# A change to a kernel

A Trainium2 kernel in Tile. Each change is traced through the code before it is run; then its result is given, and at the end why.

## The inputs

From the reference program:

~~~python
D_MODEL = 1024
BATCH = 1
SEQ = 512
DEPTH = 2
POOL_WINDOWS = (2, 4, 8, 16)
POOL_GROUPS = len(POOL_WINDOWS)
POOL_GROUP_DIM = D_MODEL // 8
POOL_DIM = POOL_GROUPS * POOL_GROUP_DIM
POOL_WMAX = max(POOL_WINDOWS)
HEAD_DIM = 64
N_Q_HEADS = D_MODEL // 128
N_KV_HEADS = 2
GQA_GROUP = N_Q_HEADS // N_KV_HEADS
ATTN_DIM = N_Q_HEADS * HEAD_DIM
KV_DIM = N_KV_HEADS * HEAD_DIM
WINDOW = 128
BLOCK = 128
ROPE_THETA = 500000.0
ROT_DIM = HEAD_DIM // 4
N_BRANCHES = 2
IN_DIM = POOL_DIM + ATTN_DIM + 2 * KV_DIM + N_BRANCHES * D_MODEL
D_FF = 2816
EPS = 1e-6
kernel_name = "hybrid_pool_swa_macaron"
_drawn_inputs = setup_inputs
def setup_inputs(seed: int = 0) -> dict:
    key = jax.random.key(seed)
    ks = jax.random.split(key, 17)
    f32 = jnp.float32
    def w(k, shape, fan_in):
        return jax.random.normal(k, shape, f32) * (fan_in ** -0.5)
    def gain(k, shape):
        return 1.0 + 0.05 * jax.random.normal(k, shape, f32)
    L = DEPTH
    return {
        "x": jax.random.normal(ks[0], (BATCH, SEQ, D_MODEL), f32),
        "ln_ffn1": gain(ks[1], (L, D_MODEL)),
        "w_ffn1_gu": w(ks[2], (L, D_MODEL, 2 * D_FF), D_MODEL),
        "w_ffn1_down": w(ks[3], (L, D_FF, D_MODEL), D_FF),
        "ln_mix": gain(ks[4], (L, D_MODEL)),
        "w_in": w(ks[5], (L, D_MODEL, IN_DIM), D_MODEL),
        "pool_w": w(ks[6], (L, POOL_GROUPS, POOL_GROUP_DIM, POOL_GROUP_DIM), POOL_GROUP_DIM),
        "pool_scale": 1.0 + 0.1 * jax.random.normal(ks[7], (L, POOL_DIM), f32),
        "w_pool_branch": w(ks[8], (L, POOL_DIM, D_MODEL), POOL_DIM),
        "q_norm": gain(ks[9], (L, HEAD_DIM)),
        "k_norm": gain(ks[10], (L, HEAD_DIM)),
        "sinks": 0.5 * jax.random.normal(ks[11], (L, N_Q_HEADS), f32),
        "w_attn_branch": w(ks[12], (L, ATTN_DIM, D_MODEL), ATTN_DIM),
        "w_out": w(ks[13], (L, D_MODEL, D_MODEL), D_MODEL),
        "ln_ffn2": gain(ks[14], (L, D_MODEL)),
        "w_ffn2_gu": w(ks[15], (L, D_MODEL, 2 * D_FF), D_MODEL),
        "w_ffn2_down": w(ks[16], (L, D_FF, D_MODEL), D_FF),
    }
def setup_inputs(seed=0):
    import zlib
    import numpy as np
    out = dict(_drawn_inputs(seed))
    spreads = {}
    factors = {'q_norm': 8.0, 'k_norm': 8.0, 'sinks': 49.945}
    for name, (base, spread) in spreads.items():
        noise = np.random.default_rng([zlib.crc32(name.encode()), seed]).standard_normal(out[name].shape)
        drawn = base * np.exp(spread * noise) if base else spread * noise
        out[name] = __import__('jax').numpy.asarray(drawn.astype(out[name].dtype))
    for name, factor in factors.items():
        out[name] = (out[name] * factor).astype(out[name].dtype)
    return out
~~~

## The kernel

This version passes the check below.

~~~python
from contextlib import ExitStack
import numpy as np
import concourse.bass as bass
import concourse.tile as tile
from concourse import mybir
from concourse._compat import with_exitstack
F32 = mybir.dt.float32
F32R = mybir.dt.float32r
I32 = mybir.dt.int32
AF = mybir.ActivationFunctionType
ALU = mybir.AluOpType
AX = mybir.AxisListType
PSUM = bass.MemoryType.PSUM
P = 128
L = 2
S = 512
D = 1024
KT = D // P
FF = 2816
HALF = 11
NH = 2
NB = S // P
HQ = 8
HKV = 2
G = 4
HD = 64
ROT = 16
EPS = 1e-6
WIN = (2, 4, 8, 16)
CH = 2048
NEG = -1e30
TB = 6
RING = 20
C_ID = 0
C_LQ = C_ID + P
C_LT = C_LQ + P
C_UT = C_LT + P
C_COS = C_UT + P
C_SIN = C_COS + NB * ROT
C_WC = C_SIN + NB * ROT
C_N = C_WC + 4 * 16
def _consts():
    c = np.zeros((P, C_N), np.float32)
    i = np.arange(P)
    c[:, C_ID:C_ID + P] = np.eye(P)
    c[:, C_LQ:C_LQ + P] = i[None, :] <= i[:, None]
    c[:, C_LT:C_LT + P] = i[:, None] <= i[None, :]
    c[:, C_UT:C_UT + P] = i[:, None] > i[None, :]
    inv = np.float32(500000.0) ** (-np.arange(0, ROT, 2, dtype=np.float32) / np.float32(ROT))
    ang = np.arange(S, dtype=np.float32)[:, None] * inv[None, :].astype(np.float32)
    cos, sin = np.cos(ang).astype(np.float32), np.sin(ang).astype(np.float32)
    cc = np.concatenate([cos, cos], 1).reshape(NB, P, ROT).transpose(1, 0, 2)
    ss = np.concatenate([-sin, sin], 1).reshape(NB, P, ROT).transpose(1, 0, 2)
    c[:, C_COS:C_COS + NB * ROT] = cc.reshape(P, -1)
    c[:, C_SIN:C_SIN + NB * ROT] = ss.reshape(P, -1)
    for g, w in enumerate(WIN):
        t = np.arange(16)
        c[:, C_WC + g * 16:C_WC + (g + 1) * 16] = (w / np.minimum(t + 1, w))[None, :]
    return c
@with_exitstack
def trunk(ctx, tc, xT, consts, vecs, rows, w_gu, w_dn, w_qkv, w_u, w_pool, w_gate, w_br, w_out, out):
    nc = tc.nc
    cp = ctx.enter_context(tc.tile_pool(name="cp", bufs=1))
    wp = ctx.enter_context(tc.tile_pool(name="wp", bufs=2))
    xp = ctx.enter_context(tc.tile_pool(name="xp", bufs=1))
    tp = ctx.enter_context(tc.tile_pool(name="tp", bufs=TB))
    sp = ctx.enter_context(tc.tile_pool(name="sp", bufs=2))
    ps = ctx.enter_context(tc.tile_pool(name="ps", bufs=4, space=PSUM))
    pa = ctx.enter_context(tc.tile_pool(name="pa", bufs=1, space=PSUM))
    cst = cp.tile([P, C_N], F32, name="cst")
    vec = cp.tile([P, L, 3 * KT + 4], F32, name="vec")
    row = cp.tile([P, L, 2 * HD + HQ], F32, name="row")
    ones = cp.tile([P, P], F32, name="ones")
    x = xp.tile([P, KT, S], F32, name="x")
    for k in range(KT):
        eng = nc.sync if k % 2 == 0 else nc.scalar
        eng.dma_start(out=x[:, k, :], in_=xT[k * P:(k + 1) * P, :])
    nc.scalar.dma_start(out=vec, in_=vecs)
    nc.scalar.dma_start(out=cst, in_=consts)
    nc.gpsimd.dma_start(out=row, in_=rows.rearrange("l n -> (l n)").partition_broadcast(P))
    nc.gpsimd.memset(ones, 1.0)
    ident = cst[:, C_ID:C_ID + P]
    def bc(ap, n, where=1):
        return ap.unsqueeze(where).broadcast_to([*ap.shape[:where], n, *ap.shape[where:]])
    plan = []
    for l in range(L):
        for f in range(2):
            if f == 1:
                plan += [("qkv", l, w_qkv[l, i], CH) for i in range(3)]
                plan += [("u", l, w_u[l, i], CH) for i in range(2)]
                plan += [("pool", l, w_pool[l], 4 * P)]
                plan += [("gate", l, w_gate[l, i], CH) for i in range(8)]
                plan += [("br", l, w_br[l, i], CH) for i in range(4)]
                plan += [("out", l, w_out[l, i], CH) for i in range(4)]
            for h in range(NH):
                plan += [("gu", l, w_gu[l, f, h * HALF + i], CH) for i in range(HALF)]
                plan += [("dn", l, w_dn[l, f, h, m], HALF * P) for m in range(KT)]
    ready = []
    at = [0]
    def fetch():
        if len(ready) >= len(plan):
            return
        kind, l, src, n = plan[len(ready)]
        raw = wp.tile([P, CH], F32, name="raw")
        wh = wp.tile([P, CH], F32R, name="wh")
        wl = wp.tile([P, CH], F32R, name="wl")
        nc.sync.dma_start(out=raw[:, :n], in_=src)
        nc.scalar.copy(out=wh[:, :n], in_=raw[:, :n])
        nc.vector.tensor_tensor(out=wl[:, :n], in0=raw[:, :n], in1=wh[:, :n].bitcast(F32), op=ALU.subtract)
        ready.append((kind, wh, wl))
    def chunk(kind):
        while len(ready) < min(at[0] + 3, len(plan)):
            fetch()
        k, wh, wl = ready[at[0]]
        assert k == kind
        at[0] += 1
        return wh, wl
    def gemm(pt, terms):
        n = len(terms)
        for i, (wh, wl, ah, al) in enumerate(terms):
            nc.tensor.matmul(pt, wh, ah, start=i == 0, stop=False)
            nc.tensor.matmul(pt, wh, al, start=False, stop=False)
            nc.tensor.matmul(pt, wl, ah, start=False, stop=i == n - 1)
    def split(hi, lo, src, scale=None):
        if scale is None:
            nc.scalar.copy(out=hi, in_=src)
            nc.vector.tensor_tensor(out=lo, in0=src, in1=hi.bitcast(F32), op=ALU.subtract)
        else:
            nc.scalar.activation(out=hi, in_=src, func=AF.Copy, scale=scale)
            nc.vector.scalar_tensor_tensor(
                out=lo, in0=src, scalar=scale, in1=hi.bitcast(F32), op0=ALU.mult, op1=ALU.subtract
            )
    def rsqrt(y, v):
        t = sp.tile(list(v.shape), F32, name="rs_t%d" % v.shape[1])
        nc.vector.tensor_scalar(
            out=y.bitcast(I32), in0=v.bitcast(I32), scalar1=1, scalar2=None, op0=ALU.logical_shift_right
        )
        nc.vector.tensor_scalar(
            out=y.bitcast(I32), in0=y.bitcast(I32), scalar1=-1.0, scalar2=float(0x5F3759DF),
            op0=ALU.mult, op1=ALU.add,
        )
        for _ in range(4):
            nc.vector.tensor_tensor(out=t, in0=y, in1=y, op=ALU.mult)
            nc.vector.scalar_tensor_tensor(out=t, in0=t, scalar=-0.5, in1=v, op0=ALU.mult, op1=ALU.mult)
            nc.vector.scalar_tensor_tensor(out=y, in0=t, scalar=1.5, in1=y, op0=ALU.add, op1=ALU.mult)
    class Norm:
        def __init__(self, gain):
            self.gain = gain
            self.n = 0
        def add(self, k):
            if self.n == 0:
                self.h = xp.tile([P, KT, S], F32R, name="xgh")
                self.l = xp.tile([P, KT, S], F32R, name="xgl")
                self.acc = xp.tile([P, S], F32, name="ssq")
            split(self.h[:, k, :], self.l[:, k, :], x[:, k, :], scale=self.gain[:, k:k + 1])
            if self.n == 0:
                nc.scalar.activation(out=self.acc, in_=x[:, k, :], func=AF.Square)
            else:
                sq = tp.tile([P, S], F32, name="sq", tag="t")
                nc.scalar.activation(out=sq, in_=x[:, k, :], func=AF.Square)
                nc.vector.tensor_tensor(out=self.acc, in0=self.acc, in1=sq, op=ALU.add)
            self.n += 1
            if self.n == KT:
                self.finish()
        def finish(self):
            pt = pa.tile([P, S], F32, name="pt_tp")
            for b in range(NB):
                nc.tensor.matmul(
                    pt[:, b:b + 1], self.acc[:, b * P:(b + 1) * P], ones[:, 0:1], start=True, stop=True
                )
            v = sp.tile([P, NB], F32, name="rs_v")
            nc.vector.tensor_scalar(
                out=v, in0=pt[:, :NB], scalar1=1.0 / D, scalar2=EPS, op0=ALU.mult, op1=ALU.add
            )
            self.rstd = xp.tile([P, NB], F32, name="rstd")
            rsqrt(self.rstd, v)
            diag = tp.tile([P, NB, P], F32, name="diag", tag="t")
            nc.vector.tensor_tensor(
                out=diag, in0=bc(ident, NB), in1=bc(self.rstd, P, 2), op=ALU.mult
            )
            pr = pa.tile([P, S], F32, name="pt_pv")
            nc.tensor.matmul(pr, ones, diag.rearrange("p b t -> p (b t)"), start=True, stop=True)
            self.R = xp.tile([P, S], F32, name="R")
            nc.scalar.copy(out=self.R, in_=pr)
        def terms(self, wh, wl, base):
            return [
                (wh[:, base + k * P:base + (k + 1) * P], wl[:, base + k * P:base + (k + 1) * P],
                 self.h[:, k, :], self.l[:, k, :])
                for k in range(KT)
            ]
    @with_exitstack
    def ffn(ctx, nm, nxt, last):
        hp = ctx.enter_context(tc.tile_pool(name="hp", bufs=1))
        for h in range(NH):
            hid = []
            for i in range(HALF):
                wh, wl = chunk("gu")
                pg = ps.tile([P, S], F32, name="mm")
                gemm(pg, nm.terms(wh, wl, 0))
                pu = ps.tile([P, S], F32, name="mm")
                gemm(pu, nm.terms(wh, wl, D))
                g = tp.tile([P, S], F32, name="g", tag="t")
                u = tp.tile([P, S], F32, name="u", tag="t")
                nc.vector.tensor_tensor(out=g, in0=pg, in1=nm.R, op=ALU.mult)
                nc.scalar.activation(out=g, in_=g, func=AF.Silu)
                nc.vector.tensor_tensor(out=u, in0=pu, in1=nm.R, op=ALU.mult)
                nc.vector.tensor_tensor(out=u, in0=u, in1=g, op=ALU.mult)
                hh = hp.tile([P, S], F32R, name=f"hh{i}")
                hl = hp.tile([P, S], F32R, name=f"hl{i}")
                split(hh, hl, u)
                hid.append((hh, hl))
            for m in range(KT):
                wh, wl = chunk("dn")
                pd = ps.tile([P, S], F32, name="mm")
                gemm(pd, [
                    (wh[:, i * P:(i + 1) * P], wl[:, i * P:(i + 1) * P], hid[i][0], hid[i][1])
                    for i in range(HALF)
                ])
                nc.vector.scalar_tensor_tensor(
                    out=x[:, m, :], in0=pd, scalar=0.5, in1=x[:, m, :], op0=ALU.mult, op1=ALU.add
                )
                if h == NH - 1:
                    if nxt is not None:
                        nxt.add(m)
                    if last:
                        nc.sync.dma_start(out=out[m * P:(m + 1) * P, :], in_=x[:, m, :])
    @with_exitstack
    def mix(ctx, l, nm, nxt):
        mp = ctx.enter_context(tc.tile_pool(name="mp", bufs=1))
        rp = ctx.enter_context(tc.tile_pool(name="rp", bufs=RING))
        q_gain = row[:, l, 0:HD]
        k_gain = row[:, l, HD:2 * HD]
        sinks = row[:, l, 2 * HD:]
        kv = mp.tile([P, NB, 4, HD], F32, name="kv")
        qs = [rp.tile([P, HQ, HD], F32, name="q", tag="r") for _ in range(NB)]
        for base in (-1, 0, 4):
            wh, wl = chunk("qkv")
            for b in range(NB):
                pt = ps.tile([P, S], F32, name="mm")
                sl = slice(b * P, (b + 1) * P)
                gemm(pt[:, :256], [
                    (nm.h[:, k, sl], nm.l[:, k, sl], wh[:, k * 256:(k + 1) * 256], wl[:, k * 256:(k + 1) * 256])
                    for k in range(KT)
                ])
                nc.scalar.activation(
                    out=(kv[:, b] if base < 0 else qs[b][:, base:base + 4, :]).rearrange("p h d -> p (h d)"),
                    in_=pt[:, :256], func=AF.Copy, scale=nm.rstd[:, b:b + 1],
                )
        qT = mp.tile([P, G, S], F32, name="qT")
        kT = mp.tile([P, S], F32, name="kT")
        for b in range(NB):
            sl = slice(b * P, (b + 1) * P)
            for z, n, gains in ((kv[:, b, 0:2, :], HKV, k_gain), (qs[b], HQ, q_gain)):
                cos = bc(cst[:, C_COS + b * ROT:C_COS + (b + 1) * ROT], n)
                sin = bc(cst[:, C_SIN + b * ROT:C_SIN + (b + 1) * ROT], n)
                sq = tp.tile([P, n, HD], F32, name="hsq", tag="t")
                nc.scalar.activation(out=sq, in_=z, func=AF.Square)
                ss = sp.tile([P, n], F32, name=f"hss{n}")
                nc.vector.tensor_reduce(out=ss, in_=sq, axis=AX.X, op=ALU.add)
                nc.vector.tensor_scalar(out=ss, in0=ss, scalar1=1.0 / HD, scalar2=EPS, op0=ALU.mult, op1=ALU.add)
                rs = sp.tile([P, n], F32, name=f"hrs{n}")
                rsqrt(rs, ss)
                nc.vector.tensor_tensor(out=z, in0=z, in1=bc(rs, HD, 2), op=ALU.mult)
                nc.vector.tensor_tensor(out=z, in0=z, in1=bc(gains, n), op=ALU.mult)
                ra = sp.tile([P, n, ROT], F32, name=f"ra{n}")
                rb = sp.tile([P, n, ROT], F32, name=f"rb{n}")
                nc.vector.tensor_tensor(out=ra, in0=z[:, :, 0:ROT], in1=cos, op=ALU.mult)
                nc.vector.tensor_tensor(out=rb[:, :, 0:8], in0=z[:, :, 8:16], in1=sin[:, :, 0:8], op=ALU.mult)
                nc.vector.tensor_tensor(out=rb[:, :, 8:16], in0=z[:, :, 0:8], in1=sin[:, :, 8:16], op=ALU.mult)
                nc.vector.tensor_tensor(out=z[:, :, 0:ROT], in0=ra, in1=rb, op=ALU.add)
                pt = pa.tile([P, S], F32, name="pt_tp")
                for j in range(n // 2):
                    nc.tensor.transpose(
                        pt[:, j * P:(j + 1) * P], z[:, 2 * j:2 * j + 2, :].rearrange("p h d -> p (h d)"), ident
                    )
                if n == HQ:
                    nc.scalar.copy(out=qT[:, :, sl], in_=pt.rearrange("p (j t) -> p j t", j=G))
                else:
                    nc.scalar.copy(out=kT[:, sl], in_=pt[:, :P])
        us = [rp.tile([P, S], F32, name="u", tag="r") for _ in WIN]
        for i in range(2):
            wh, wl = chunk("u")
            for j in range(2):
                pt = ps.tile([P, S], F32, name="mm")
                gemm(pt, nm.terms(wh, wl, j * D))
                nc.vector.tensor_tensor(out=us[2 * i + j], in0=pt, in1=nm.R, op=ALU.mult)
        wph, wpl = chunk("pool")
        ph = mp.tile([P, 4, S], F32R, name="ph")
        pl = mp.tile([P, 4, S], F32R, name="pl")
        def pool(g):
            w = WIN[g]
            cur = us[g]
            step = 1
            while step < w:
                nx = tp.tile([P, S], F32, name="win", tag="t")
                nc.vector.tensor_copy(out=nx[:, :step], in_=cur[:, :step])
                nc.vector.tensor_tensor(out=nx[:, step:], in0=cur[:, step:], in1=cur[:, :S - step], op=ALU.add)
                cur, step = nx, step * 2
            nc.vector.tensor_tensor(
                out=cur[:, 0:16], in0=cur[:, 0:16], in1=cst[:, C_WC + g * 16:C_WC + (g + 1) * 16], op=ALU.mult
            )
            d = tp.tile([P, S], F32, name="d", tag="t")
            nc.vector.scalar_tensor_tensor(
                out=d, in0=cur, scalar=1.0 / w, in1=us[g], op0=ALU.mult, op1=ALU.subtract
            )
            dh = tp.tile([P, S], F32R, name="dh", tag="t")
            dl = tp.tile([P, S], F32R, name="dl", tag="t")
            split(dh, dl, d)
            pt = ps.tile([P, S], F32, name="mm")
            gemm(pt, [(wph[:, g * P:(g + 1) * P], wpl[:, g * P:(g + 1) * P], dh, dl)])
            split(ph[:, g, :], pl[:, g, :], pt, scale=vec[:, l, 3 * KT + g:3 * KT + g + 1])
        ah = mp.tile([P, G, S], F32R, name="ah")
        al = mp.tile([P, G, S], F32R, name="al")
        nsink = sp.tile([P, HQ], F32, name="nsink")
        nc.vector.tensor_scalar(out=nsink, in0=sinks, scalar1=-1.0, scalar2=None, op0=ALU.mult)
        state = {}
        def attend_scores(b, h):
            pr = slice(h * HD, (h + 1) * HD)
            sc = pa.tile([P, G, 2 * P], F32, name="sc")
            lo = b * P - P if b else 0
            for j in range(G):
                nc.tensor.matmul(
                    sc[:, j, (0 if b else P):], qT[pr, j, b * P:(b + 1) * P], kT[pr, lo:(b + 1) * P],
                    start=True, stop=True,
                )
            s = tp.tile([P, G, P], F32, name="s", tag="t")
            if b:
                nc.scalar.copy(out=s, in_=sc[:, :, 0:P])
            else:
                nc.gpsimd.memset(s, NEG)
            nc.vector.copy_predicated(
                out=s, mask=bc(cst[:, C_LQ:C_LQ + P].bitcast(I32), G), data=sc[:, :, P:]
            )
            hs = slice(h * G, (h + 1) * G)
            m = sp.tile([P, G], F32, name="m")
            nc.vector.tensor_reduce(out=m, in_=s, axis=AX.X, op=ALU.max)
            nm_ = sp.tile([P, G], F32, name="nm")
            nc.vector.scalar_tensor_tensor(
                out=nm_, in0=m, scalar=-0.125, in1=nsink[:, hs], op0=ALU.mult, op1=ALU.min
            )
            den = sp.tile([P, G], F32, name="den")
            for j in range(G):
                nc.scalar.activation(
                    out=s[:, j, :], in_=s[:, j, :], func=AF.Exp, bias=nm_[:, j:j + 1], scale=0.125,
                    accum_out=den[:, j:j + 1],
                )
            es = sp.tile([P, G], F32, name="es")
            nc.vector.tensor_tensor(out=es, in0=nm_, in1=sinks[:, hs], op=ALU.add)
            nc.scalar.activation(out=es, in_=es, func=AF.Exp)
            nc.vector.tensor_tensor(out=den, in0=den, in1=es, op=ALU.add)
            nc.vector.reciprocal(out=den, in_=den)
            nc.vector.tensor_tensor(out=s, in0=s, in1=bc(den, P, 2), op=ALU.mult)
            state[b, h] = s
        def attend_values(b):
            pv = pa.tile([P, S], F32, name="pt_pv")
            for h in range(HKV):
                s = state.pop((b, h))
                pr = slice(h * HD, (h + 1) * HD)
                pt = pa.tile([P, S], F32, name="pt_tp")
                for j in range(G):
                    nc.tensor.transpose(pt[:, j * P:(j + 1) * P], s[:, j, :], ident)
                ptv = pt.rearrange("p (j t) -> p j t", j=G)
                p1 = tp.tile([P, G, P], F32, name="p1", tag="t")
                nc.vector.tensor_tensor(out=p1, in0=ptv, in1=bc(cst[:, C_LT:C_LT + P], G), op=ALU.mult)
                if b:
                    p0 = tp.tile([P, G, P], F32, name="p0", tag="t")
                    nc.vector.tensor_tensor(out=p0, in0=ptv, in1=bc(cst[:, C_UT:C_UT + P], G), op=ALU.mult)
                    nc.tensor.matmul(
                        pv[pr, :], kv[:, b - 1, 2 + h, :], p0.rearrange("p j t -> p (j t)"), start=True, stop=False
                    )
                nc.tensor.matmul(
                    pv[pr, :], kv[:, b, 2 + h, :], p1.rearrange("p j t -> p (j t)"), start=b == 0, stop=True
                )
            sl = slice(b * P, (b + 1) * P)
            split(ah[:, :, sl], al[:, :, sl], pv.rearrange("p (j t) -> p j t", j=G))
        z = []
        for i in range(8):
            wh, wl = chunk("gate")
            for j in range(2):
                pt = ps.tile([P, S], F32, name="mm")
                gemm(pt, nm.terms(wh, wl, j * D))
                z.append(rp.tile([P, S], F32, name="z", tag="r"))
                nc.vector.tensor_tensor(out=z[-1], in0=pt, in1=nm.R, op=ALU.mult)
            if i < 4:
                pool(i)
            b = i // 2
            attend_scores(b, i % 2)
            if i % 2:
                attend_values(b)
        y = []
        for i in range(4):
            wh, wl = chunk("br")
            for j in range(4):
                nc.scalar.activation(out=z[4 * i + j], in_=z[4 * i + j], func=AF.Sigmoid)
            for j in range(2):
                m = 2 * i + j
                pt0 = ps.tile([P, S], F32, name="mm")
                pt1 = ps.tile([P, S], F32, name="mm")
                for which, (pt, th, tl) in enumerate(((pt0, ph, pl), (pt1, ah, al))):
                    base = (j * 2 + which) * 4 * P
                    gemm(pt, [
                        (wh[:, base + k * P:base + (k + 1) * P], wl[:, base + k * P:base + (k + 1) * P],
                         th[:, k, :], tl[:, k, :])
                        for k in range(4)
                    ])
                t0 = tp.tile([P, S], F32, name="g", tag="t")
                t1 = tp.tile([P, S], F32, name="u", tag="t")
                nc.vector.tensor_tensor(out=t0, in0=pt0, in1=z[2 * m], op=ALU.mult)
                nc.vector.tensor_tensor(out=t1, in0=pt1, in1=z[2 * m + 1], op=ALU.mult)
                nc.vector.tensor_tensor(out=t1, in0=t1, in1=t0, op=ALU.add)
                y.append((rp.tile([P, S], F32R, name="yh", tag="r"), rp.tile([P, S], F32R, name="yl", tag="r")))
                split(*y[-1], t1)
        for i in range(4):
            wh, wl = chunk("out")
            for j in range(2):
                m = 2 * i + j
                pt = ps.tile([P, S], F32, name="mm")
                gemm(pt, [
                    (wh[:, j * D + k * P:j * D + (k + 1) * P], wl[:, j * D + k * P:j * D + (k + 1) * P],
                     *y[k])
                    for k in range(KT)
                ])
                nc.vector.tensor_tensor(out=x[:, m, :], in0=pt, in1=x[:, m, :], op=ALU.add)
                nxt.add(m)
    gain = lambda l, i: vec[:, l, i * KT:(i + 1) * KT]
    nm = Norm(gain(0, 0))
    for k in range(KT):
        nm.add(k)
    for l in range(L):
        nxt = Norm(gain(l, 1))
        ffn(nm, nxt, False)
        nm, nxt = nxt, Norm(gain(l, 2))
        mix(l, nm, nxt)
        nm, nxt = nxt, (Norm(gain(l + 1, 0)) if l + 1 < L else None)
        ffn(nm, nxt, l + 1 == L)
        nm = nxt
def _tiles(w):
    k, f = w.shape
    return w.reshape(k // P, P, f // P, P).transpose(2, 1, 0, 3)
def _pack(i):
    f32 = lambda a: np.asarray(a, dtype=np.float32)
    i = {k: f32(v) for k, v in i.items()}
    g = {}
    g["xT"] = np.ascontiguousarray(i["x"][0].T)
    g["consts"] = _consts()
    col = lambda v: v.reshape(-1, P).T
    g["vecs"] = np.ascontiguousarray(np.stack([
        np.concatenate([col(i["ln_ffn1"][l]), col(i["ln_mix"][l]), col(i["ln_ffn2"][l]), col(i["pool_scale"][l])], 1)
        for l in range(L)], 1))
    g["rows"] = np.stack([
        np.concatenate([i["q_norm"][l], i["k_norm"][l], i["sinks"][l]])
        for l in range(L)])
    gu, dn = [], []
    for l in range(L):
        for f in ("ffn1", "ffn2"):
            w = _tiles(i[f"w_{f}_gu"][l])
            n = FF // P
            gu.append(np.stack([w[:n], w[n:]], 2).reshape(n, P, CH))
            d = _tiles(i[f"w_{f}_down"][l])
            dn.append(d.reshape(KT, P, NH, HALF * P).transpose(2, 0, 1, 3))
    g["w_gu"] = np.stack(gu).reshape(L, 2, FF // P, P, CH)
    g["w_dn"] = np.stack(dn).reshape(L, 2, NH, KT, P, HALF * P)
    qkv, u, gate, br, wo = [], [], [], [], []
    for l in range(L):
        w = i["w_in"][l]
        wu, wq, wkv, wg = w[:, :512], w[:, 512:1024], w[:, 1024:1280], w[:, 1280:]
        wq = wq.reshape(D, HKV, G, HD).transpose(0, 2, 1, 3).reshape(D, 512)
        qkv.append(np.stack([
            a.reshape(KT, P, 256).transpose(1, 0, 2).reshape(P, CH) for a in (wkv, wq[:, :256], wq[:, 256:])]))
        u.append(_tiles(wu).reshape(2, 2, P, D).transpose(0, 2, 1, 3).reshape(2, P, CH))
        t = _tiles(wg).reshape(2, KT, P, D)
        gate.append(t.transpose(1, 2, 0, 3).reshape(KT, P, CH))
        a = _tiles(i["w_pool_branch"][l]).reshape(KT, P, 512)
        b = i["w_attn_branch"][l].reshape(HKV, G, HD, D).transpose(1, 0, 2, 3).reshape(512, D)
        b = _tiles(b).reshape(KT, P, 512)
        t = np.stack([a, b], 2).reshape(4, 2, P, 2 * 512)
        br.append(t.transpose(0, 2, 1, 3).reshape(4, P, CH))
        t = _tiles(i["w_out"][l]).reshape(4, 2, P, D)
        wo.append(t.transpose(0, 2, 1, 3).reshape(4, P, CH))
    g["w_qkv"], g["w_u"], g["w_gate"] = np.stack(qkv), np.stack(u), np.stack(gate)
    g["w_pool"] = i["pool_w"].transpose(0, 2, 1, 3).reshape(L, P, 4 * P)
    g["w_br"], g["w_out"] = np.stack(br), np.stack(wo)
    return {k: np.ascontiguousarray(v) for k, v in g.items()}
_ORDER = ["xT", "consts", "vecs", "rows", "w_gu", "w_dn", "w_qkv", "w_u", "w_pool", "w_gate", "w_br", "w_out"]
def kernel(**inputs):
    import concourse.bacc as bacc
    from concourse.bass_utils import run_bass_kernel_spmd
    arrays = _pack(inputs)
    nc = bacc.Bacc("TRN2", target_bir_lowering=False, num_devices=1)
    args = [
        nc.dram_tensor(f"in_{n}", arrays[n].shape, mybir.dt.from_np(arrays[n].dtype), kind="ExternalInput").ap()
        for n in _ORDER
    ]
    out = nc.dram_tensor("out_xT", (D, S), F32, kind="ExternalOutput").ap()
    with tile.TileContext(nc) as tc:
        trunk(tc, *args, out)
    r = run_bass_kernel_spmd(nc, [{f"in_{n}": arrays[n] for n in _ORDER}], core_ids=[0])
    return np.ascontiguousarray(r.results[0]["out_xT"].T)[None]
~~~

## The check

Each version is built for the chip and then run in the instruction-level simulator with its race detector on. The run must end, and the outputs must be finite and agree with the reference within bounds. A version can fail by a data race, a semaphore race, a deadlock, NaN or inf, wrong values, a read of memory that it has not written, or a refusal by the build. The simulator fills memory that was never written with NaN and refuses most reads of bytes that still belong to an earlier tile. Tile gives a tile its slot at its first write; tiles of one tag take their slots in the order in which the code first writes them, while other ready work may be reordered; a deadlock over slots is found when the kernel is built.

## Change 1, to the kernel above

~~~diff
--- before.py
+++ after.py
@@ -31,6 +31,7 @@
 NEG = -1e30
 TB = 6
 RING = 20
+ATT = ((0,), (1,), (2,), (3,), (4,), (5,), (6, 7), ())
 C_ID = 0
 C_LQ = C_ID + P
 C_LT = C_LQ + P
@@ -72,11 +73,7 @@
     row = cp.tile([P, L, 2 * HD + HQ], F32, name="row")
     ones = cp.tile([P, P], F32, name="ones")
     x = xp.tile([P, KT, S], F32, name="x")
-    for k in range(KT):
-        eng = nc.sync if k % 2 == 0 else nc.scalar
-        eng.dma_start(out=x[:, k, :], in_=xT[k * P:(k + 1) * P, :])
     nc.scalar.dma_start(out=vec, in_=vecs)
-    nc.scalar.dma_start(out=cst, in_=consts)
     nc.gpsimd.dma_start(out=row, in_=rows.rearrange("l n -> (l n)").partition_broadcast(P))
     nc.gpsimd.memset(ones, 1.0)
     ident = cst[:, C_ID:C_ID + P]
@@ -104,6 +101,23 @@
         raw = wp.tile([P, CH], F32, name="raw")
         wh = wp.tile([P, CH], F32R, name="wh")
         wl = wp.tile([P, CH], F32R, name="wl")
+        if not ready:
+            cut = lambda t, p: t.rearrange("p (j k f) -> p j k f", j=2, k=KT)[:, :, 2 * p:2 * p + 2, :]
+            for p in range(KT // 2):
+                for k in (2 * p, 2 * p + 1):
+                    nc.sync.dma_start(out=x[:, k, :], in_=xT[k * P:(k + 1) * P, :])
+                    if k % 2 == 0:
+                        nc.sync.dma_start(out=cut(raw, p), in_=cut(src, p))
+            nc.scalar.dma_start(out=cst, in_=consts)
+            for p in range(KT // 2):
+                for k in (2 * p, 2 * p + 1):
+                    first.split(k)
+                    if k % 2 == 0:
+                        split(cut(wh, p), cut(wl, p), cut(raw, p))
+            for k in range(KT):
+                first.square(k)
+            ready.append((kind, wh, wl))
+            return
         nc.sync.dma_start(out=raw[:, :n], in_=src)
         nc.scalar.copy(out=wh[:, :n], in_=raw[:, :n])
         nc.vector.tensor_tensor(out=wl[:, :n], in0=raw[:, :n], in1=wh[:, :n].bitcast(F32), op=ALU.subtract)
@@ -115,12 +129,17 @@
         assert k == kind
         at[0] += 1
         return wh, wl
+    def term(pt, i, n, wh, wl, ah, al):
+        nc.tensor.matmul(pt, wh, ah, start=i == 0, stop=False)
+        nc.tensor.matmul(pt, wh, al, start=False, stop=False)
+        nc.tensor.matmul(pt, wl, ah, start=False, stop=i == n - 1)
     def gemm(pt, terms):
-        n = len(terms)
-        for i, (wh, wl, ah, al) in enumerate(terms):
-            nc.tensor.matmul(pt, wh, ah, start=i == 0, stop=False)
-            nc.tensor.matmul(pt, wh, al, start=False, stop=False)
-            nc.tensor.matmul(pt, wl, ah, start=False, stop=i == n - 1)
+        for i, t in enumerate(terms):
+            term(pt, i, len(terms), *t)
+    def gemm2(p0, t0, p1, t1):
+        for i, (a, b) in enumerate(zip(t0, t1)):
+            term(p0, i, len(t0), *a)
+            term(p1, i, len(t1), *b)
     def split(hi, lo, src, scale=None):
         if scale is None:
             nc.scalar.copy(out=hi, in_=src)
@@ -148,11 +167,15 @@
             self.gain = gain
             self.n = 0
         def add(self, k):
-            if self.n == 0:
+            self.split(k)
+            self.square(k)
+        def split(self, k):
+            if k == 0:
                 self.h = xp.tile([P, KT, S], F32R, name="xgh")
                 self.l = xp.tile([P, KT, S], F32R, name="xgl")
                 self.acc = xp.tile([P, S], F32, name="ssq")
             split(self.h[:, k, :], self.l[:, k, :], x[:, k, :], scale=self.gain[:, k:k + 1])
+        def square(self, k):
             if self.n == 0:
                 nc.scalar.activation(out=self.acc, in_=x[:, k, :], func=AF.Square)
             else:
@@ -196,9 +219,8 @@
             for i in range(HALF):
                 wh, wl = chunk("gu")
                 pg = ps.tile([P, S], F32, name="mm")
-                gemm(pg, nm.terms(wh, wl, 0))
                 pu = ps.tile([P, S], F32, name="mm")
-                gemm(pu, nm.terms(wh, wl, D))
+                gemm2(pg, nm.terms(wh, wl, 0), pu, nm.terms(wh, wl, D))
                 g = tp.tile([P, S], F32, name="g", tag="t")
                 u = tp.tile([P, S], F32, name="u", tag="t")
                 nc.vector.tensor_tensor(out=g, in0=pg, in1=nm.R, op=ALU.mult)
@@ -383,10 +405,10 @@
                 nc.vector.tensor_tensor(out=z[-1], in0=pt, in1=nm.R, op=ALU.mult)
             if i < 4:
                 pool(i)
-            b = i // 2
-            attend_scores(b, i % 2)
-            if i % 2:
-                attend_values(b)
+            for n in ATT[i]:
+                attend_scores(n // 2, n % 2)
+                if n % 2:
+                    attend_values(n // 2)
         y = []
         for i in range(4):
             wh, wl = chunk("br")
@@ -423,9 +445,7 @@
                 nc.vector.tensor_tensor(out=x[:, m, :], in0=pt, in1=x[:, m, :], op=ALU.add)
                 nxt.add(m)
     gain = lambda l, i: vec[:, l, i * KT:(i + 1) * KT]
-    nm = Norm(gain(0, 0))
-    for k in range(KT):
-        nm.add(k)
+    nm = first = Norm(gain(0, 0))
     for l in range(L):
         nxt = Norm(gain(l, 1))
         ffn(nm, nxt, False)
@@ -492,7 +512,7 @@
         for n in _ORDER
     ]
     out = nc.dram_tensor("out_xT", (D, S), F32, kind="ExternalOutput").ap()
-    with tile.TileContext(nc) as tc:
+    with tile.TileContext(nc, schedule_with_timeline_sim=True) as tc:
         trunk(tc, *args, out)
     r = run_bass_kernel_spmd(nc, [{f"in_{n}": arrays[n] for n in _ORDER}], core_ids=[0])
     return np.ascontiguousarray(r.results[0]["out_xT"].T)[None]
~~~

### Trace

1. The hunks, in order.
 - `ATT` is a schedule table for the attention calls.
 - The prologue loses the eight `x` loads and the `cst` load.
 - `fetch` gains a first-call branch. It touches `x`, `cst`, the first `raw`/`wh`/`wl`, and the `xgh`, `xgl`, `ssq`, tag `t` tiles.
 - `term` is factored out of `gemm`, and `gemm2` interleaves two accumulations into two `mm` tiles.
 - `Norm.add` becomes `split` plus `square`.
 - `ffn` uses `gemm2`, with `pg` and `pu` both created first.
 - `mix` runs its attention from `ATT`.
 - The first norm loop is removed and `first` is bound.
 - `TileContext` gets `schedule_with_timeline_sim=True`.

2. Moved loads: who writes `x` and `cst` before the first read? `ident = cst[:, C_ID:C_ID + P]` only forms a view. The first caller is `ffn(nm, nxt, False)`, whose first `chunk("gu")` finds `ready` empty and calls `fetch`. That issues `x[:, k, :]` for k = 0,1 (p=0), then 2,3, 4,5 and 6,7, so all eight slices are loaded. `cst` follows. `first.split(k)` reads `x` and `vec`, and `vec` is still loaded in the prologue. The first reader of `cst` is `diag` in `finish`, reached from the eighth `first.square(k)`, after the `cst` load in the code. Each read therefore has an earlier write recorded, and Tile supplies the wait.

3. Names. `first` is a local of `trunk`, bound by `nm = first = Norm(gain(0, 0))` before the loop that calls `ffn`, so the closure in `fetch` resolves. Inside the class, the method `split` calls bare `split(self.h[:, k, :], ...)`. A class body's names are not visible from its methods, so this is `trunk`'s four-argument function and does not recurse. `first.split(k)` reaches the method. Names are sound.

4. Coverage of the first weights. `cut` views 2048 columns as j=2, k=8, f=128 and takes `2 * p:2 * p + 2`. Trip p=0 covers columns 0..255 and 1024..1279. p=1 covers 256..511 and 1280..1535. p=3 ends with 768..1023 and 1792..2047. The inner test `k % 2 == 0` makes it one DMA and one split per p. The union is all 2048 columns of `raw`, `wh` and `wl`. `nm.terms(wh, wl, 0)` and `nm.terms(wh, wl, D)` read columns 0..1023 and 1024..2047, all written. The first plan entry is `gu` with n = CH, so no shorter chunk takes this path.

5. Is `[128, 2, 2, 128]` legal? The three free steps are 1024, 128, 1, and the last two merge into a 256-element run. Dim 0 still steps one row, and the Trainium skill says later dims are element steps along the partition, which these are. The Trainium skill also names three 3-D patterns as the two-tensor VectorE layout; three free dims beside the channel count fit that, and two after merging. `wh` and `wl` are float32r outputs of ScalarE and VectorE, the same dtypes and engines as on the ordinary path, in SBUF. DMA moves 1 KiB runs, few per engine. No objection stands.

6. Norm state. `split(0)` allocates `h`, `l`, `acc`. `square(0)` sees `self.n == 0` and writes `acc`; squares 1..7 add a `sq`; `self.n` becomes 8 and `finish` runs once. Later norms call `add(k)` from k=0, so allocation and the `acc` write match as well. The one-slot `xgh` is retaken by `nxt.add(m)` only in the `dn` loop of the last half, after every `gu` matmul reading the old one.

7. Could the first fetch stall over slots? `chunk` requests three chunks while `wp` has two slots. The third `wh` waits for readers of the first: gemm2 of chunk 0. Those matmuls need `first`'s `h` and `l`, the first `wh`/`wl` and two `mm` banks. All are produced earlier in code, none behind chunk 2's `wh`. Tag `t` sees seven `sq`, then `diag`, then `g`, `u`; each `sq` is freed by its add, and `diag` by its matmul. Other ready work may pass the blocked copy, so no cycle appears.

8. gemm2 in PSUM. `pg` and `pu` are `[128, 512]` float32, 2 KiB each: one bank apiece, from four `mm` banks. With `pt_tp` 1, `pt_pv` 1 and `sc` 2 (4 KiB), the sum is 8. Trip i=0 runs three matmuls into `pg` with start first, then three into `pu` with its own start. Does the second start clear the first group's bits? The zero region is the one bank written, so no. Trip 7 sets stop in each. Per bank, the terms are in the old order and values are unchanged. The next HALF trip takes the other two banks and the one after waits for `g`/`u` evacuation, which depends on `R`, finished independently of these banks.

9. `ATT`: n runs 0..5 at i=0..5, then 6 and 7 at i=6, then none. Every pair is covered, and `attend_values(3)` pops `(3,0)` and `(3,1)`. Worst tag `t` use there: two `s`, then `p1`, `p0`, `p1`, `p0`, six tiles on six slots, with earlier ones freed by PE matmuls. During pools i<4 the sequence is the old one: at i=3 `s` for n=2 is live while four `nx` pass, each freed by its successor. `ah`/`al` are complete before `br`. Tag `r` order is untouched: 16 `z` plus 4 `u`, with `qs` released by the transposes.

10. The scheduling flag. What `schedule_with_timeline_sim` does is not printed, and the Trainium skill does not say. It bears on order and timing; dependencies and slots remain Tile's. It leaves some uncertainty over slot deadlock, though step 7 found no cycle in the dependencies.

11. Weighing. The riskiest new access is the piecewise read of the first `wh`/`wl`, closed by `cut(wh, p), cut(wl, p), cut(raw, p)` over four p covering all columns. Next is the interleaved accumulation, closed by separate `mm` banks. No fault is found, so the forecast is a pass, with residual doubt on the flag.

Verdict before the run: it passes the check (chance of passing: 88 in 100).

### Result

The version passed the check.

## Why change 1 passed

A near version deadlocked:

~~~text
DeadlockException: Deadlock detected!
Tile wh_179 (needed by I-182, InstTensorCopy from kernel.py::108) is waiting for a slot of tag 'wh' (without tag= or offset=, a tile's tag is its name) of pool 'wp' (bufs=2); all of that tag's slots are held by wh_167, wh_173.
If the tiles on a line above must be live at the same time, raise bufs= for their tag or give some of them another tag.
  line 495, in kernel: with tile.TileContext(nc, linearize=True) as tc:
~~~

From that version to this one (the hunks that bear on the fault; 6 others are left out):

~~~diff
--- before.py
+++ after.py
@@ -105,4 +102,21 @@
         wh = wp.tile([P, CH], F32R, name="wh")
         wl = wp.tile([P, CH], F32R, name="wl")
+        if not ready:
+            cut = lambda t, p: t.rearrange("p (j k f) -> p j k f", j=2, k=KT)[:, :, 2 * p:2 * p + 2, :]
+            for p in range(KT // 2):
+                for k in (2 * p, 2 * p + 1):
+                    nc.sync.dma_start(out=x[:, k, :], in_=xT[k * P:(k + 1) * P, :])
+                    if k % 2 == 0:
+                        nc.sync.dma_start(out=cut(raw, p), in_=cut(src, p))
+            nc.scalar.dma_start(out=cst, in_=consts)
+            for p in range(KT // 2):
+                for k in (2 * p, 2 * p + 1):
+                    first.split(k)
+                    if k % 2 == 0:
+                        split(cut(wh, p), cut(wl, p), cut(raw, p))
+            for k in range(KT):
+                first.square(k)
+            ready.append((kind, wh, wl))
+            return
         nc.sync.dma_start(out=raw[:, :n], in_=src)
         nc.scalar.copy(out=wh[:, :n], in_=raw[:, :n])
@@ -197,7 +220,6 @@
                 wh, wl = chunk("gu")
                 pg = ps.tile([P, S], F32, name="mm")
-                gemm(pg, nm.terms(wh, wl, 0))
                 pu = ps.tile([P, S], F32, name="mm")
-                gemm(pu, nm.terms(wh, wl, D))
+                gemm2(pg, nm.terms(wh, wl, 0), pu, nm.terms(wh, wl, D))
                 g = tp.tile([P, S], F32, name="g", tag="t")
                 u = tp.tile([P, S], F32, name="u", tag="t")
@@ -493,5 +513,5 @@
     ]
     out = nc.dram_tensor("out_xT", (D, S), F32, kind="ExternalOutput").ap()
-    with tile.TileContext(nc, linearize=True) as tc:
+    with tile.TileContext(nc, schedule_with_timeline_sim=True) as tc:
         trunk(tc, *args, out)
     r = run_bass_kernel_spmd(nc, [{f"in_{n}": arrays[n] for n in _ORDER}], core_ids=[0])
~~~

The place most likely to break is the prefetch. `while len(ready) < min(at[0] + 3, len(plan)):` asks for three chunks, while `wp` has `bufs=2`. The third `wh` can only take the slot of the first, whose last readers are the matmuls written after that third `fetch`.

The near version shows the failure. Its message has `wh_179` waiting for a slot held by `wh_167` and `wh_173`, needed by I-182, an InstTensorCopy, likely `nc.scalar.copy(out=wh[:, :n], in_=raw[:, :n])` for the third chunk. It was built with `linearize=True`. The name and the result suggest that instructions kept their written order, so the matmuls that would free `wh_167` sat behind the blocked copy.

This version is built with `tile.TileContext(nc, schedule_with_timeline_sim=True)`, without `linearize=True`. Tile may then place the ready `gemm2` matmuls of chunk 0 first. Those need `first`'s `h` and `l` and the first `wh` and `wl`, all written ahead of the third chunk. The rule comes from the check's statement that other ready work may be reordered, and from the message. The original kernel had the same three-ahead fetch and was protected by plain `tile.TileContext(nc)`.

On a chip. No chip run of this version is shown, and a pass in the simulator leaves that open.

The trace in hindsight. The forecast was right. Step 7 decided it: the third `wh` waits for chunk 0's matmuls, and "Other ready work may pass the blocked copy".

Step 6 is false in "only in the dn loop of the last half". `mix` also calls `nxt.add(m)`, in its `out` loop. There the old `xgh` readers, the `qkv`, `u` and `gate` matmuls, are written earlier, so the conclusion holds.

Step 10 rested on the unprinted meaning of `schedule_with_timeline_sim`; the result settles that it builds and passes here. The bank sum in step 8 (4 + 1 + 1 + 2 = 8) and the `cut` ranges in step 4 recount correctly.

To carry over. When a change touches the scheduling options of a Tile kernel that prefetches more chunks than its pool has slots, check whether the readers that free the oldest slot may still be scheduled ahead of the blocked write; here three chunks on two slots work only with that freedom.
